# A change to a kernel

A Trainium2 kernel in raw Bass. Each change is traced through the code before it is run; then its result is given, and at the end why.

## The inputs

From the reference program:

~~~python
D_MODEL = 1024
BATCH = 1
SEQ = 256
DEPTH = 1
GRID_W = 64
MEM_LEN = 256
MEM_HEADS = 4
MEM_HEAD_DIM = 128
HEAD_DIM = 64
NA_HEADS = 8
NA_WIN_ROWS = 8
NA_WIN_COLS = 16
DIL_GROUPS = ((128, 1), (512, 4), (2048, 16))
DIL_HEADS_PER_GROUP = 4
DIL_HEADS = DIL_HEADS_PER_GROUP * len(DIL_GROUPS)
DIL_BLOCK = 128
T5_BUCKETS = 32
T5_MAX_DIST = 1024
N_EXPERTS = 32
TOP_K = 4
D_FF = D_MODEL
SWIGLU_ALPHA = 1.702
SWIGLU_LIMIT = 7.0
MOE_BLOCK = 128
RMS_EPS = 1e-6
NEG_INF = -1e30
N_BRANCH = 3
WIDTH_A = NA_HEADS * HEAD_DIM
WIDTH_B = DIL_HEADS * HEAD_DIM
WIDTH_B_OUT = DIL_HEADS_PER_GROUP * HEAD_DIM
WIDTH_C = MEM_HEADS * MEM_HEAD_DIM
IN_COLS = 3 * WIDTH_A + 3 * WIDTH_B + WIDTH_C + N_BRANCH * D_MODEL
kernel_name = "hybrid_gated_na_dilated_mem_moe_encoder"
_drawn_inputs = setup_inputs
def setup_inputs(seed: int = 0) -> dict:
    key = jax.random.key(seed)
    ks = jax.random.split(key, 24)
    f32 = jnp.float32
    nrm = lambda k, shape, s: jax.random.normal(k, shape, f32) * s
    L = DEPTH
    return {
        "x": nrm(ks[0], (BATCH, SEQ, D_MODEL), 1.0),
        "mem": nrm(ks[1], (BATCH, MEM_LEN, D_MODEL), 1.0),
        "attn_norm_g": 1.0 + nrm(ks[2], (L, D_MODEL), 0.02),
        "mem_norm_g": 1.0 + nrm(ks[3], (L, D_MODEL), 0.02),
        "w_in": nrm(ks[4], (L, D_MODEL, IN_COLS), D_MODEL ** -0.5),
        "w_mem_kv": nrm(ks[5], (L, D_MODEL, 2 * WIDTH_C), D_MODEL ** -0.5),
        "na_rpb": nrm(ks[6], (L, NA_HEADS, 2 * NA_WIN_ROWS - 1, 2 * NA_WIN_COLS - 1), 0.2),
        "t5_rel_bias": nrm(ks[7], (T5_BUCKETS, DIL_HEADS), 0.2),
        "w_branch_a": nrm(ks[8], (L, WIDTH_A, D_MODEL), WIDTH_A ** -0.5),
        "w_branch_b": nrm(ks[9], (L, WIDTH_B_OUT, D_MODEL), WIDTH_B_OUT ** -0.5),
        "w_branch_c": nrm(ks[10], (L, WIDTH_C, D_MODEL), WIDTH_C ** -0.5),
        "w_out": nrm(ks[11], (L, D_MODEL, D_MODEL), D_MODEL ** -0.5),
        "ffn_norm_g": 1.0 + nrm(ks[12], (L, D_MODEL), 0.02),
        "router_w": nrm(ks[13], (L, D_MODEL, N_EXPERTS), D_MODEL ** -0.5),
        "router_b": nrm(ks[14], (L, N_EXPERTS), 0.01),
        "expert_w_gate_up": nrm(ks[15], (L, N_EXPERTS, D_MODEL, 2 * D_FF), D_MODEL ** -0.5),
        "expert_b_gate_up": nrm(ks[16], (L, N_EXPERTS, 2 * D_FF), 0.02),
        "expert_w_down": nrm(ks[17], (L, N_EXPERTS, D_FF, D_MODEL), D_FF ** -0.5),
        "expert_b_down": nrm(ks[18], (L, N_EXPERTS, D_MODEL), 0.02),
        "final_norm_g": 1.0 + nrm(ks[19], (D_MODEL,), 0.02),
    }
def setup_inputs(seed=0):
    import zlib
    import numpy as np
    out = dict(_drawn_inputs(seed))
    spreads = {}
    factors = {'mem_norm_g': 5.021,
     'expert_b_gate_up': 5.124,
     'expert_b_down': 5.932,
     'final_norm_g': 8.055,
     'na_rpb': 2.867,
     't5_rel_bias': 6.426,
     'router_b': 3.416}
    for name, (base, spread) in spreads.items():
        noise = np.random.default_rng([zlib.crc32(name.encode()), seed]).standard_normal(out[name].shape)
        drawn = base * np.exp(spread * noise) if base else spread * noise
        out[name] = __import__('jax').numpy.asarray(drawn.astype(out[name].dtype))
    for name, factor in factors.items():
        out[name] = (out[name] * factor).astype(out[name].dtype)
    return out
~~~

## The kernel

This version passes the check below. Parts that the changes do not touch are left out, as marked.

~~~python
import math
from contextlib import ExitStack
import numpy as np
import concourse.bass as bass
from concourse import mybir
F32 = mybir.dt.float32
F32R = mybir.dt.float32r
I32 = mybir.dt.int32
ALU = mybir.AluOpType
ACT = mybir.ActivationFunctionType
AX_X = mybir.AxisListType.X
P = 128
D = 1024
KC = D // P
S = 256
T = S // P
MEM = 256
GRID_W, WIN_COLS, WIN_ROWS = 64, 16, 8
NA_HEADS, HD = 8, 64
DIL = (1, 4, 16)
DIL_WINDOW = (128, 512, 2048)
GROUP_HEADS = 4
DIL_HEADS = GROUP_HEADS * len(DIL)
MEM_HEADS, MEM_HD = 4, 128
T5_BUCKETS, T5_MAX_DIST = 32, 1024
EXPERTS, TOP_K = 32, 4
ALPHA, LIMIT, EPS = 1.702, 7.0, 1e-6
NEG = -1e30
SENTINEL = -3e38
REPLACED = -3.2e38
NO_SLOT = 4096.0
BLK = 64
CHUNK = 2048
RING = 16
FRONT_RING = 6
SPLIT_SLOT = 6
SCORE_SLOT = 10
FRONT_SLOT = 12
FRONT_WORK = 19200
IMAGES = 3
EXPERT_CHUNKS = 12
MAX_OVERFLOW = S * TOP_K // BLK
REL = 2 * S
IMG = 3 * P
SLOTS_W = 256
FRONT = ([("mem", i) for i in range(4)] + [("in", i) for i in (15, 16)] + [("in", i) for i in range(15)]
# ... lines 47 to 50 left out
NF = len(FRONT)
OUT0 = NF - 4
LAST_A, ONLY_B = FRONT.index(("branch_a", 1)), FRONT.index(("branch_b", 0))
PLAIN = [sum(not kind.startswith("branch") for kind, _ in FRONT[:i]) for i in range(NF + 1)]
MERGE_BANK = (6, 7, 2, 3)
UNITS = [("C", 0, 0), ("C", 1, 0)] + [("A", j, 0) for j in range(4)] + [("B", j, g) for j in range(2) for g in range(3)]
NU = len(UNITS)
OUTPUT_OF = [0, 1, 2, 3, 4, 5, 6, 6, 6, 7, 7, 7]
TURN_LAG, PV_LAG = 3, 4
STEP_AFTER = {6: 0, 7: 1, 10: 2, 11: 3, 12: 4, 13: 5, 18: 6, 19: 7, 20: 8, 22: 9, 23: 10, 24: 11, 27: 12, 28: 13, 29: 14,
              30: 15}
T5_STORE_AFTER = 11
STEP_SLOT = {s: i for i, s in STEP_AFTER.items()}
IMAGE_AFTER = {u: 9 if u < 2 + IMAGES else STEP_SLOT[u - IMAGES] + FRONT_RING for u in range(2, NU)}
EARLY_AFTER = {36: (0, 1), 37: (2, 3), 38: (4, 5)}
EARLY = 6
QK_DONE, QKV_DONE = {"C": 6, "A": 10, "B": 18}, {"C": 6, "A": 12, "B": 21}
QKT = {0: 0, 1: 2, 2: 4, 3: 6, 6: 8, 7: 10, 8: 12, 9: 14, 10: 16, 11: 18, 15: 20, 16: 22}
V_COL = {4: 0, 5: 256, 12: 512, 13: 768, 14: 1024}
Q_SCALE = {0: HD ** -0.5, 1: HD ** -0.5, 6: HD ** -0.5, 7: HD ** -0.5, 8: HD ** -0.5,
           15: MEM_HD ** -0.5, 16: MEM_HD ** -0.5}
GATE_BRANCH = {**{i: (0, i - 17) for i in range(17, 21)}, **{i: (1, i - 25) for i in range(25, 29)},
               **{i: (0, i - 21) for i in range(21, 25)}}
def image_rows(u):
    kind, j, g = UNITS[u]
    return 2 * j if kind == "A" else NA_HEADS + g * GROUP_HEADS + 2 * j
def unit_blocks(u):
    kind, j, g = UNITS[u]
    if kind == "A":
        return j, 4 + j, 128 * j
    b = g * 2 + j
    return 8 + b, 14 + b, 512 + 128 * b
PART_PAIRS = ((0, 0), (1, 0), (0, 1))
def output_blocks(o):
    kind, j, _ = UNITS[last_unit_of(o)]
    return {"C": (20 + 2 * j, 2), "A": (j, 1), "B": (16 + j, 1)}[kind]
def last_unit_of(o):
    return max(u for u in range(NU) if OUTPUT_OF[u] == o)
def build(nc, t):
# ... lines 90 to 95 left out
    b_gu = t["expert_b_gate_up"]
    na_rows = t["na_rows"]
    t5_scratch = nc.dram_tensor("t5_scratch", [DIL_HEADS, REL], F32, kind="Internal").ap()
    with ExitStack() as ctx:
        def sb(name, shape, dt=F32):
            return ctx.enter_context(nc.sbuf_tensor(name, shape, dt))
        def sem(name):
            return ctx.enter_context(nc.semaphore(name))
        ident = sb("ident", [P, P])
        earlier = sb("earlier", [P, P])
        ones = sb("ones", [P, P])
        na_mask = sb("na_mask", [P, GRID_W])
# ... lines 108 to 113 left out
        h_at = nc.sbuf_base - 2 * KC * S * 4
        rw = sb("router_w_sb", [P, KC, EXPERTS])
        rb = sb("router_b_sb", [P, EXPERTS])
        stack4 = sb("stack4", [P, EXPERTS])
        sumsq = sb("sumsq", [P, 4, T])
        rstd = sb("rstd", [P, 4, T])
        row_max = sb("row_max", [P, NU, 4])
        neg_max = sb("neg_max", [P, 8, 4])
# ... lines 122 to 126 left out
        FRONT0, MOE0 = FRONT_SLOT * CHUNK, RING * CHUNK
        arena = nc.alloc_sbuf_tensor_at("arena", [P, FRONT0 + FRONT_WORK], F32, offset=base)
        ring = arena[:, 0:RING * CHUNK].rearrange("p (r c) -> p r c", r=RING)
        def split_at(name, at, *dims):
            return nc.alloc_sbuf_tensor_at(name, [P, *dims], F32R, offset=base + 4 * at)
        def area(off, *dims):
            n = int(np.prod(dims))
            assert off + n <= FRONT0 + FRONT_WORK
            flat = arena[:, off:off + n]
            if len(dims) == 2:
                return flat.rearrange("p (a b) -> p a b", a=dims[0])
            if len(dims) == 3:
                return flat.rearrange("p (a b c) -> p a b c", a=dims[0], b=dims[1])
            if len(dims) == 4:
                return flat.rearrange("p (a b c d) -> p a b c d", a=dims[0], b=dims[1], c=dims[2])
            return flat
# ... lines 143 to 149 left out
        onehot = area(FRONT0 + 10496, REL)[0:T5_BUCKETS + 3, :]
# ... lines 151 to 158 left out
        mergedHL = split_at("merged_T_parts", RING * CHUNK, 2, KC, S)
        mHL = split_at("mem_T_parts", FRONT0 + 4352, 2, KC, MEM)
        XT = nc.alloc_sbuf_tensor_at("gathered_T", [P, 2, KC, 2 * BLK], F32, offset=h_at)
        place = [MOE0]
        def moe(*dims):
            at = place[0]
            place[0] += int(np.prod(dims))
            return area(at, *dims)
        brow = moe(2 * D)
        b_dn = moe(D)[0:EXPERTS, :]
        final_g = moe(D)
        iota = moe(D)
        x1T = area(place[0], KC, S)
        P_pair = moe(T, 2 * BLK)
        PW = moe(T, 2 * BLK)
        WT = moe(2, S)
        gate_c, up_c, sig = moe(512), moe(512), moe(512)
        aT = moe(4, P)
        y_sb = moe(512)
        logits, top8, replaced = moe(T, 40), moe(T, 8), moe(T, 40)
        mask, neg_top = moe(T, EXPERTS), moe(T)
        prob, prob_m, w_sum, w_inv, w_sel = moe(T, EXPERTS), moe(T, EXPERTS), moe(T), moe(T), moe(T, EXPERTS)
        keys = moe(T, EXPERTS + 4)
# ... lines 182 to 191 left out
        ps = ctx.enter_context(nc.psum_tensor("ps", [P, 8, 512], F32))
        landed = [sem(f"landed{i}") for i in range(RING)]
        first_in, t5_in_done, consts_in = sem("first_in"), sem("t5_in_done"), sem("consts_in")
# ... lines 195 to 197 left out
        image_in = [sem(f"image_in{i}") for i in range(IMAGES)]
        iota_in, b_dn_in, final_g_in = sem("iota_in"), sem("b_dn_in"), sem("final_g_in")
        branch_evac = sem("branch_evac")
        brow_in = [sem(f"brow_in{i}") for i in range(2)]
        out_saved = sem("out_saved")
        chunk_used = sem("chunk_used")
        gcols_ps, gcols_ok = sem("gcols_ps"), sem("gcols_ok")
# ... lines 205 to 220 left out
        merged_ready = sem("merged_ready")
# ... lines 222 to 228 left out
        gate_ready, gu_drained, sig_ready = sem("gate_ready"), sem("gu_drained"), sem("sig_ready")
# ... lines 230 to 236 left out
        def front_landed(eng, i):
            eng.wait_ge(landed[i % FRONT_RING], 16 * (i // FRONT_RING + 1))
        def ring_slot(c):
            return (c + SCORE_SLOT) % RING
        def front_fills(r):
            return len(range(r, NF, FRONT_RING)) if r < FRONT_RING else 0
        def bcast(ap, axis, n):
            dims = [list(d) for d in ap.ap]
            return bass.AP(ap.tensor, ap.offset, dims[:axis] + [[0, n]] + dims[axis:])
        def reversed_tiles(ap):
            dims = [list(d) for d in ap.ap]
            step, n = dims[-1]
            return bass.AP(ap.tensor, ap.offset + (P - 1) * step, dims[:-1] + [[P * step, n // P], [-step, P]])
        def output_parts(o):
            b, n = output_blocks(o)
            src = ps[:, 4 + o % 2, 0:n * S]
            if UNITS[last_unit_of(o)][0] == "C":
                return qkP[:, b:b + 2, :], mkP[:, b - 20:b - 18, :], src.rearrange("p (h q) -> p h q", h=2)
            low = b + (4 if b < 4 else 2)
            return (qkP[:, b, :].rearrange("p (t q) -> p t q", t=T), qkP[:, low, :].rearrange("p (t q) -> p t q", t=T),
                    reversed_tiles(src))
        @block.sync
        def _(sp):
            def load_weights(e, j, r):
                if j < KC:
                    src = w_gu[bass.ds(e, 1), :, j, :].rearrange("o p c -> (o p) c")
                    dst = ring[:, r, :]
                else:
                    src = w_dn[bass.ds(e, 1), :, 2 * (j - KC):2 * (j - KC) + 2, :].rearrange("o p k c -> (o p) k c")
                    dst = ring[:, r, :].rearrange("p (k c) -> p k c", k=2)
                sp.dma_start(dst, src).then_inc(landed[r], 16)
# ... lines 268 to 305 left out
                    rows, row = (na_rows, row) if row < NA_HEADS else (t5_scratch, row - NA_HEADS)
                    sp.dma_start(image[:, (u - 2) % IMAGES], bass.AP(rows.tensor, row * REL, [[1, P], [REL, 2], [1, IMG]])
                                 ).then_inc(image_in[(u - 2) % IMAGES], 16)
            def load_bias(e, bias_slot):
                sp.dma_start(brow[64 * bias_slot:64 * bias_slot + 1, :], b_gu[0, bass.ds(e, 1), :]
                             ).then_inc(brow_in[bias_slot], 16)
            def load_expert(e, c, bias_slot, wait_for):
                for j in range(EXPERT_CHUNKS):
                    r = ring_slot(c + j)
                    wait_for(j)
                    if j == 0:
                        load_bias(e, bias_slot)
                    load_weights(e, j, r)
            def first_lap(n):
                def wait_for(j):
                    c = EXPERT_CHUNKS * n + j
                    r = ring_slot(c)
                    if j == 0 and n >= 2:
                        sp.wait_ge(chunk_used, NF + EXPERT_CHUNKS * (n - 2) + 1)
                    if c >= RING:
                        sp.wait_ge(chunk_used, NF + c - RING + 1)
                    elif r < FRONT_RING:
                        sp.wait_ge(chunk_used, max(i for i in range(NF) if i % FRONT_RING == r) + 1)
                    elif r < SCORE_SLOT:
                        sp.wait_ge(chunk_used, NF)
                return wait_for
            sp.wait_ge(merged_ready, 4)
            sp.dma_start(iota, bass.AP(t["iota"].tensor, 0, [[0, P], [1, D]])).then_inc(iota_in, 16)
            for j in range(EARLY, EXPERT_CHUNKS):
                if j == EXPERT_CHUNKS - 1:
                    sp.wait_ge(chunk_used, NF)
                    sp.dma_start(b_dn, t["expert_b_down"].rearrange("l e c -> (l e) c")).then_inc(b_dn_in, 16)
                    load_bias(0, 0)
                first_lap(0)(j)
                load_weights(0, j, ring_slot(j))
            sp.dma_start(final_g, bass.AP(t["final_norm_g"].tensor, 0, [[0, P], [1, D]])).then_inc(final_g_in, 16)
            for e in range(1, 4):
                load_expert(e, EXPERT_CHUNKS * e, e % 2, first_lap(e))
            with sp.Fori(1, EXPERTS // 4) as it:
                for q in range(4):
                    def wait_for(j):
                        sp.wait_ge(chunk_used, it * (4 * EXPERT_CHUNKS) + (NF + EXPERT_CHUNKS * q + j - RING + 1))
                    load_expert(it * 4 + q, EXPERT_CHUNKS * q, q % 2, wait_for)
            sp.wait_ge(routed, 1)
            n_over = sp.value_load(ovf[0:1, MAX_OVERFLOW:MAX_OVERFLOW + 1], min_val=0, max_val=MAX_OVERFLOW)
            with sp.If(0 < n_over):
                with sp.Fori(0, MAX_OVERFLOW) as b:
                    with sp.If(b < n_over):
                        e_b = sp.value_load(ovf[0:1, bass.ds(b, 1)], min_val=0, max_val=EXPERTS - 1)
                        def wait_for(j):
                            sp.wait_ge(chunk_used, b * EXPERT_CHUNKS + (NF + EXPERT_CHUNKS * (EXPERTS - 1) + j + 1))
                        load_expert(e_b, 0, 0, wait_for)
            for tt in range(T):
                sp.wait_ge(final_ready, 2 * tt + 2)
                sp.dma_start(t["out"].rearrange("b (t p) d -> (b p) t d", p=P)[:, tt, :], final[:, tt, :]).then_inc(out_saved, 16)
            sp.wait_ge(out_saved, 32)
        @block.gpsimd
        def _(pool):
            pool.wait_ge(mem_in[1], 16)
            pool.dma_start(na_mask[:], t["na_mask"]).then_inc(consts_in, 16)
            pool.dma_start(earlier[:], t["earlier"]).then_inc(consts_in, 16)
            pool.dma_start(stack4[:], t["stack4"]).then_inc(consts_in, 16)
            pool.dma_start(rw[:], t["router_w"].rearrange("l (k p) e -> (l p) k e", p=P)).then_inc(consts_in, 16)
            pool.dma_start(rb[:], bass.AP(t["router_b"].tensor, 0, [[0, P], [1, EXPERTS]])).then_inc(consts_in, 16)
            for i in range(NF):
                front_landed(pool, i)
                for h in range(2):
                    half = slice(h * CHUNK // 2, (h + 1) * CHUNK // 2)
                    pool.wait_ge(high_ready, 2 * i + h + 1)
                    last = nc.gpsimd.tensor_tensor(wHL[:, i % 2, 1, half], ring[:, i % FRONT_RING, half],
                                                   wHL[:, i % 2, 0, half].bitcast(F32), ALU.subtract)
                last.then_inc(low_ready, 1)
            pool.wait_ge(rstd_ready, 1)
            for tt in range(T):
                last = nc.gpsimd.tensor_scalar(xn[:, tt, :], x[:, tt, :], rstd[:, 2, tt:tt + 1], None, ALU.mult)
            last.then_inc(normed, 1)
        @block.tensor
        def _(pe):
            def mm(out, lhsT, rhs, start, stop, **kw):
                return nc.tensor.matmul(out, lhsT, rhs, start=start, stop=stop, **kw)
            def turn(src, m, first_bank):
                pe.wait_ge(normed, m + 1)
                for k in range(KC):
                    for tt in range(T):
                        last = nc.tensor.transpose(ps[:, first_bank + k // 2, (k % 2) * S + tt * P:(k % 2) * S + (tt + 1) * P],
                                                   src[:, tt, k * P:(k + 1) * P], ident[:])
                    if k % 2:
                        last.then_inc(turned, 1)
# ... lines 394 to 450 left out
            def turn_x1(s):
                pe.wait_ge(front_evac, PLAIN[OUT0 + s + 1])
                for k in range(2):
                    for tt in range(T):
                        last = nc.tensor.transpose(ps[:, 2 + s, k * S + tt * P:k * S + (tt + 1) * P],
                                                   x[:, tt, (2 * s + k) * P:(2 * s + k + 1) * P], ident[:])
                last.then_inc(x1_turned, 1)
            def router_part(s):
                pe.wait_ge(x1T_dve if s % 2 else x1T_act, s // 2 + 1)
                for k in range(2):
                    last = mm(ps[32 * s:32 * s + EXPERTS, 6, 0:S], rw[:, 2 * s + k, :], x1T[:, 2 * s + k, :], k == 0, k == 1)
                return last
            def parts_of_chunk(i, a, k, kc):
                if a == 0 and k % (kc // 2) == 0:
                    pe.wait_ge(high_ready, 2 * i + 1 + k // (kc // 2))
                if a == 2 and k == 0:
                    pe.wait_ge(low_ready, i + 1)
            def turn_merged(q):
                pe.wait_ge(merged_ready, q + 1)
                for k in range(2):
                    for tt in range(T):
                        last = nc.tensor.transpose(ps[:, MERGE_BANK[q], k * S + tt * P:k * S + (tt + 1) * P],
                                                   xn[:, tt, (2 * q + k) * P:(2 * q + k + 1) * P], ident[:])
                last.then_inc(turned, 1)
# ... lines 475 to 540 left out
                if ONLY_B < i < OUT0:
                    turn_merged(i - ONLY_B - 1)
            turn_x1(3)
            pe.wait_ge(consts_in, 80)
            for c in range(4):
                last = router_part(c)
            last.then_inc(parts_ps, 1)
# ... lines 548 to 558 left out
            def gather_half(half, width, bank=3):
                for k in range(4):
                    for tt in range(T):
                        last = mm(ps[:, bank, k * P:k * P + width], xn[:, tt, (4 * half + k) * P:(4 * half + k + 1) * P],
                                  P_pair[:, tt, 0:width], tt == 0, tt == T - 1)
                last.then_inc(gathered, 1)
            def scatter(by_bank=None):
                for tt in range(T):
                    for hn in range(2):
                        if by_bank and tt + hn:
                            last.then_inc(by_bank, 1)
                        last = mm(ps[:, 4 + 2 * tt + hn, :], WT_of[0][64 * hn:64 * hn + 64, tt * P:(tt + 1) * P],
                                  y_sb[64 * hn:64 * hn + 64, :], False, False, skip_group_check=True)
                if by_bank:
                    last.then_inc(by_bank, 1)
            WT_of = [None]
            def bias_rows(n, bias_slot, bias_fill):
                pe.wait_ge(brow_in[bias_slot], bias_fill)
                pe.wait_ge(gu_drained, n + 1)
                for b in range(2):
                    for h in range(2):
                        mm(ps[64 * h:64 * h + 64, b, :], ones[64 * bias_slot:64 * bias_slot + 1, 0:BLK],
                           brow[64 * bias_slot:64 * bias_slot + 1, b * D + 512 * h:b * D + 512 * (h + 1)], True, False)
            def expert(n, c, fills, wt_slot, xt, xt_fill, gather, next_bias, wait_rows=None, one_wt=False):
                def slot(j):
                    return ring_slot(c + j)
                def chunk_landed(j):
                    pe.wait_ge(landed[slot(j)], (fills + ((c + j) // RING + 1 + front_fills(slot(j)))) * 16)
                if wait_rows:
                    wait_rows()
                for k in range(KC):
                    chunk_landed(k)
                    for b in range(2):
                        for h in range(2):
                            last = mm(ps[64 * h:64 * h + 64, b, :], xt[:, k, :],
                                      ring[:, slot(k), b * D + 512 * h:b * D + 512 * (h + 1)], False, k == KC - 1)
                    last.then_inc(chunk_used, 1)
                    if k == 3:
                        if WT_of[0] is not None:
                            pe.wait_ge(y_ready, n)
                        if one_wt:
                            scatter()
                        pe.wait_ge(PW_ready, n + 1)
                        for tt in range(T):
                            last = nc.tensor.transpose(ps[:, 3, tt * P:(tt + 1) * P], PW[:, tt, :], ident[:])
                        last.then_inc(WT_ps, 1)
                if WT_of[0] is None:
                    open_sums()
                elif not one_wt:
                    scatter()
                WT_of[0] = WT[:, wt_slot, :]
                gather()
                pe.wait_ge(act_ready, n + 1)
                for f in range(4):
                    last = nc.tensor.transpose(ps[:, 2, f * P:(f + 1) * P], sig[:, f * P:(f + 1) * P], ident[:])
                last.then_inc(aT_ps, 1)
                if next_bias:
                    next_bias()
                pe.wait_ge(aT_ready, n + 1)
                pe.wait_ge(XT_ready, xt_fill)
                for j in range(KC, EXPERT_CHUNKS):
                    chunk_landed(j)
                    for kk in range(2):
                        k = 2 * (j - KC) + kk
                        for hn in range(2):
                            last = mm(ps[64 * hn:64 * hn + 64, 3, :], aT[:, k % 4, BLK * (k // 4):BLK * (k // 4) + BLK],
                                      ring[:, slot(j), kk * D + 512 * hn:kk * D + 512 * (hn + 1)],
                                      k == 0, k == KC - 1)
                    last.then_inc(chunk_used, 1)
# ... lines 628 to 631 left out
            def open_sums():
                pe.wait_ge(wT_ok, 1)
                pe.wait_ge(b_dn_in, 16)
                for tt in range(T):
                    for hn in range(2):
                        mm(ps[:, 4 + 2 * tt + hn, :], wT_sel[:, tt * P:(tt + 1) * P], b_dn[:, 512 * hn:512 * (hn + 1)],
                           True, False, skip_group_check=True)
# ... lines 639 to 642 left out
            def four_experts(it, last_four=False):
                for q in range(4):
                    n = it * 4 + q
                    def gather():
                        pe.wait_ge(P_ready, it * 2 + (q // 2 + 2))
                        pe.wait_ge(WT_ready, n + 1)
                        gather_half(q % 2, 2 * BLK)
                    def wait_rows():
                        pe.wait_ge(XT_ready, n + 2)
                    def next_bias():
                        bias_rows(n + 1, (q + 1) % 2, (it * 2 + ((q + 1) // 2 + 1)) * 16)
                    expert(n, EXPERT_CHUNKS * q, it * 3, q % 2,
                           XT[:, q // 2, :, BLK * (q % 2):BLK * (q % 2) + BLK], n + 3, gather,
                           None if last_four and q == 3 else next_bias, None if q % 2 else wait_rows)
            bias_rows(0, 0, 16)
            four_experts(0)
            with pe.Fori(1, EXPERTS // 4 - 1) as it:
                four_experts(it)
            four_experts(EXPERTS // 4 - 1, True)
            n_over = pe.value_load(ovf[0:1, MAX_OVERFLOW:MAX_OVERFLOW + 1], min_val=0, max_val=MAX_OVERFLOW)
            with pe.If(0 < n_over):
                with pe.Fori(0, MAX_OVERFLOW) as b:
                    with pe.If(b < n_over):
# ... lines 666 to 670 left out
                            gather_half(half, BLK)
                        pe.wait_ge(XT_ready, b * 2 + (EXPERTS + 4))
                        WT_of[0] = WT[:, 1, :]
                        bias_rows(n, 0, (b + (EXPERTS // 2 + 1)) * 16)
                        expert(n, 0, b + EXPERTS * EXPERT_CHUNKS // RING, 1, XT[:, 0, :, 0:BLK], b * 2 + (EXPERTS + 4),
                               lambda: pe.wait_ge(WT_ready, n + 1), None, one_wt=True)
            pe.wait_ge(y_ready, EXPERTS)
            with pe.If(0 < n_over):
# ... lines 679 to 682 left out
        def _(act):
            def square_sums(src, junk, m, arrive=None):
                for tt in range(T):
                    if arrive:
                        act.wait_ge(arrive[tt], 16)
                    last = nc.scalar.activation(junk[:, tt, :], src[:, tt, :], ACT.Square, accum_out=sumsq[:, m, tt:tt + 1])
                last.then_inc(sq_done, 1)
                act.wait_ge(sq_done, m + 1)
                nc.scalar.activation(rstd[:, m, :], sumsq[:, m, :], ACT.Sqrt, scale=1.0 / D, bias=eps[:, 0:1]
                                     ).then_inc(std_ready, 1)
            def high_of_turned(parts, turn_no, gain, banks, first=0):
                for q, bank in enumerate(banks, first):
                    act.wait_ge(turned, 4 * turn_no + q + 1)
                    if gain is None:
                        last = nc.scalar.copy(parts[:, 0, 2 * q:2 * q + 2, :], ps[:, bank, :].rearrange("p (k t) -> p k t", k=2))
                    else:
                        for k in (2 * q, 2 * q + 1):
                            last = nc.scalar.mul(parts[:, 0, k, :], ps[:, bank, (k % 2) * S:(k % 2 + 1) * S],
                                                 g_cols[:, gain * KC + k:gain * KC + k + 1])
                    last.then_inc(h_high, 1)
            def high_part(i):
                front_landed(act, i)
                if i >= 2:
                    act.wait_ge(chunk_used, i - 1)
                for h in range(2):
                    half = slice(h * CHUNK // 2, (h + 1) * CHUNK // 2)
                    nc.scalar.copy(wHL[:, i % 2, 0, half], ring[:, i % FRONT_RING, half]).then_inc(high_ready, 1)
# ... lines 710 to 718 left out
            def exps(u):
                kind, j, g = UNITS[u]
                o = OUTPUT_OF[u]
                act.wait_ge(max_ready, o + 1)
                for hh in range(2):
                    for tt in range(T):
                        p = scores[:, u % 4, hh, tt, :]
                        last = nc.scalar.activation(p, p, ACT.Exp, bias=neg_max[:, o, 2 * hh + tt:2 * hh + tt + 1],
                                                    accum_out=exp_sum[:, u, 2 * hh + tt:2 * hh + tt + 1])
                last.then_inc(exp_done, 1)
# ... lines 729 to 793 left out
                    last.then_inc(x1T_act, 1)
            act.wait_ge(sums_ready, 1)
            nc.scalar.activation(rstd[:, 2, :], sumsq[:, 2, :], ACT.Sqrt, scale=1.0 / D, bias=eps[:, 0:1]).then_inc(std_ready, 1)
            act.wait_ge(top_ready, 1)
            for tt in range(T):
                last = nc.scalar.activation(prob[:, tt, :], logits[:, tt, 0:EXPERTS], ACT.Exp, bias=neg_top[:, tt:tt + 1])
            last.then_inc(probs_exp, 1)
            def move_gathered(half, xt, width, count_before, bank=3):
                act.wait_ge(gathered, count_before + 1)
                for k in range(4):
                    c = 4 * half + k
                    last = nc.scalar.mul(xt[:, c, 0:width], ps[:, bank, k * P:k * P + width],
                                         g_cols[:, 2 * KC + c:2 * KC + c + 1])
                last.then_inc(XT_ready, 1)
            for half in range(2):
                move_gathered(half, XT[:, 0], 2 * BLK, half, 3 - half)
            def expert(n, wt_slot, gathered_next):
                act.wait_ge(WT_ps, n + 2)
                nc.scalar.copy(WT[:, wt_slot, :], ps[:, 3, 0:S]).then_inc(WT_ready, 1)
                act.wait_ge(gate_ready, n + 1)
                nc.scalar.activation(sig, gate_c, ACT.Sigmoid, scale=ALPHA).then_inc(sig_ready, 1)
                gathered_next()
                act.wait_ge(chunk_used, NF + EXPERT_CHUNKS * (n + 1))
                nc.scalar.copy(y_sb, ps[:, 3, :]).then_inc(y_ready, 1)
# ... lines 818 to 843 left out
        def _(dve):
            vec = nc.vector
            links = [0]
            def link(i):
                links[0] += 1
                i.then_inc(dve_chain, 1)
                dve.wait_ge(dve_chain, links[0])
            def normalise(src, dst, m):
                dve.wait_ge(std_ready, m + 1)
                link(vec.reciprocal(rstd[:, m, :], rstd[:, m, :]))
                for tt in range(T):
                    last = vec.tensor_scalar(dst[:, tt, :], src[:, tt, :], rstd[:, m, tt:tt + 1], None, ALU.mult)
                last.then_inc(normed, 1)
# ... lines 857 to 869 left out
            def merge(y, gate_buf, lo, width, add):
                m, g = xn[:, :, lo:lo + width], gates[:, gate_buf, :, lo:lo + width]
                if not add:
                    return vec.tensor_tensor(m, g, y, ALU.mult)
                link(vec.tensor_tensor(g, g, y, ALU.mult))
                return vec.tensor_tensor(m, m, g, ALU.add)
# ... lines 876 to 890 left out
            for i, (kind, n) in enumerate(FRONT):
# ... lines 892 to 920 left out
                if i in STEP_AFTER:
                    s = STEP_AFTER[i]
                    if s < NU:
# ... lines 924 to 927 left out
                        if kind_u != "C":
                            b = (s - 2) % IMAGES
                            dve.wait_ge(image_in[b], 16 * ((s - 2) // IMAGES + 1))
                            if kind_u == "A":
                                dve.wait_ge(consts_in, 80)
                                im = image[:, b].rearrange("p h (r c) -> p (h r) c", c=GRID_W)
                                link(vec.tensor_tensor(im, im, bcast(na_mask[:], 1, 2 * IMG // GRID_W), ALU.add))
                        for tt in range(T):
# ... lines 936 to 1006 left out
            vec.tensor_copy(wT_sel, ps[0:EXPERTS, 1, 0:S]).then_inc(wT_ok, 1)
            def gather_matrix(col, width, slots):
                for tt in range(T):
                    last = vec.tensor_scalar(P_pair[:, tt, col:col + width], slots, keys_at[0][:, tt, keys_at[1]], None,
                                             ALU.is_equal)
                return last
            keys_at = [keys, slice(0, 1)]
            dve.wait_ge(iota_in, 16)
            gather_matrix(0, BLK, iota[:, 0:BLK])
            keys_at[1] = slice(1, 2)
            gather_matrix(BLK, BLK, iota[:, 0:BLK]).then_inc(P_ready, 1)
            link(vec.tensor_scalar(extra, count, float(BLK), None, ALU.is_gt))
            for lim in (2 * BLK, 3 * BLK):
                link(vec.tensor_scalar(tmp_a[:, 0, :], count, float(lim), None, ALU.is_gt))
                link(vec.tensor_tensor(extra, extra, tmp_a[:, 0, :], ALU.add))
# ... lines 1022 to 1030 left out
            link(vec.tensor_scalar(ovf_f, ovf_f, float(EXPERTS - 1), None, ALU.min))
            link(vec.tensor_copy(ovf[:, 0:MAX_OVERFLOW], ovf_f))
            vec.tensor_copy(ovf[:, MAX_OVERFLOW:], ends[:, EXPERTS - 1:EXPERTS]).then_inc(routed, 1)
            def expert(n, key_tile, slots, e):
                dve.wait_ge(WT_ps, n + 1)
                for tt in range(T):
                    last = vec.tensor_scalar(PW[:, tt, :].rearrange("p (a s) -> p a s", a=2), bcast(slots, 1, 2),
                                             key_tile[:, tt, e], w_sel[:, tt, e], ALU.is_equal, ALU.mult)
                last.then_inc(PW_ready, 1)
                dve.wait_ge(chunk_used, NF + EXPERT_CHUNKS * n + KC)
                vec.tensor_scalar(gate_c, ps[:, 0, :], LIMIT, None, ALU.min).then_inc(gate_ready, 1)
                vec.tensor_scalar(up_c, ps[:, 1, :], -LIMIT, LIMIT, ALU.max, ALU.min).then_inc(gu_drained, 1)
                dve.wait_ge(gate_ready, n + 1)
                dve.wait_ge(gu_drained, n + 2)
                vec.scalar_tensor_tensor(up_c, up_c, 1.0, gate_c, ALU.add, ALU.mult).then_inc(prod_ready, 1)
                dve.wait_ge(prod_ready, n + 1)
                dve.wait_ge(sig_ready, n + 1)
                vec.tensor_tensor(sig, up_c, sig, ALU.mult).then_inc(act_ready, 1)
                dve.wait_ge(aT_ps, n + 1)
                vec.tensor_copy(aT, ps[:, 2, :].rearrange("p (f s) -> p f s", f=4)).then_inc(aT_ready, 1)
            with dve.Fori(0, EXPERTS // 4) as it:
                for q in range(4):
# ... lines 1053 to 1056 left out
                            keys_at[1] = bass.ds(n + (2 + a), 1)
                            last = gather_matrix(BLK * a, BLK, iota[:, 0:BLK])
                        last.then_inc(P_ready, 1)
                    expert(n, keys, iota[:, 0:BLK], bass.ds(n, 1))
            dve.wait_ge(routed, 1)
            n_over = dve.value_load(ovf[0:1, MAX_OVERFLOW:MAX_OVERFLOW + 1], min_val=0, max_val=MAX_OVERFLOW)
            with dve.If(0 < n_over):
                with dve.Fori(0, MAX_OVERFLOW) as b:
                    with dve.If(b < n_over):
                        e_b = dve.value_load(ovf[0:1, bass.ds(b, 1)], min_val=0, max_val=EXPERTS - 1)
                        slots = iota[:, bass.ds(b * BLK, BLK)]
                        dve.wait_ge(gathered, b * 2 + (EXPERTS + 2))
                        keys_at[0], keys_at[1] = okeys, bass.ds(e_b, 1)
                        gather_matrix(0, BLK, slots).then_inc(P_ready, 1)
                        expert(b + EXPERTS, okeys, slots, bass.ds(e_b, 1))
            for b in range(2 * T):
                tt, cols = b // 2, slice(512 * (b % 2), 512 * (b % 2) + 512)
                dve.wait_ge(sums_done, b + 1)
# ... lines 1075 to 1083 left out
def t5_bucket(rel):
    half = T5_BUCKETS // 2
    exact = half // 2
    n = np.abs(rel)
    large = exact + (np.log(np.maximum(n, 1).astype(np.float32) / exact) / math.log(T5_MAX_DIST / exact)
                     * (half - exact)).astype(np.int32)
    return np.where(rel > 0, half, 0) + np.where(n < exact, n, np.minimum(large, half - 1))
def constants():
    rel = np.arange(REL) - (S - 1)
    onehot = np.zeros((T5_BUCKETS + 3, REL), np.float32)
    onehot[t5_bucket(rel), np.arange(REL)] = 1.0
# ... lines 1095 to 1097 left out
    group = np.zeros((3, DIL_HEADS), np.float32)
# ... lines 1099 to 1101 left out
    start = np.clip(col - WIN_COLS // 2, 0, GRID_W - WIN_COLS)
    ok = (col[None] >= start[:, None]) & (col[None] < start[:, None] + WIN_COLS)
    na_mask = np.tile(np.where(ok, 0.0, NEG).astype(np.float32), (P // GRID_W, 1))[::-1].copy()
    return {"bucket_onehot": onehot, "group_of_head": group, "na_mask": na_mask, "ident": np.eye(P, dtype=np.float32),
            "stack4": np.tile(np.eye(EXPERTS, dtype=np.float32), (4, 1)),
            "earlier": np.triu(np.ones((P, P), np.float32), 1), "iota": np.arange(D, dtype=np.float32)}
_DIRECT = ["x", "mem", "w_in", "w_mem_kv", "t5_rel_bias", "w_branch_a", "w_branch_b", "w_branch_c", "w_out", "router_w",
           "router_b", "expert_w_gate_up", "expert_b_gate_up", "expert_w_down", "expert_b_down", "final_norm_g"]
def kernel(**inputs):
# ... lines 1111 to 1123 left out
    t = {n: nc.dram_tensor(f"in_{n}", a.shape, mybir.dt.from_np(a.dtype), kind="ExternalInput").ap()
         for n, a in arrays.items()}
    t["out"] = nc.dram_tensor("out_0", (1, S, D), F32, kind="ExternalOutput").ap()
# ... lines 1127 to 1130 left out
~~~

## The check

Each version is built for the chip and then run in the instruction-level simulator with its race detector on. The run must end, and the outputs must be finite and agree with the reference within bounds. A version can fail by a data race, a semaphore race, a deadlock, NaN or inf, wrong values, a read of memory that it has not written, or a refusal by the build. The simulator fills memory that was never written with NaN and refuses most reads of bytes that still belong to an earlier tile.

## Change 1, to the kernel above

~~~diff
--- before.py
+++ after.py
@@ -115,6 +115,7 @@
         rw = sb("router_w_sb", [P, KC, EXPERTS])
         rb = sb("router_b_sb", [P, EXPERTS])
         stack4 = sb("stack4", [P, EXPERTS])
+        pick_raw = sb("pick_raw", [P, 2, EXPERTS + 1])
         sumsq = sb("sumsq", [P, 4, T])
         rstd = sb("rstd", [P, 4, T])
         row_max = sb("row_max", [P, NU, 4])
@@ -159,12 +160,15 @@
         mergedHL = split_at("merged_T_parts", RING * CHUNK, 2, KC, S)
         mHL = split_at("mem_T_parts", FRONT0 + 4352, 2, KC, MEM)
         XT = nc.alloc_sbuf_tensor_at("gathered_T", [P, 2, KC, 2 * BLK], F32, offset=h_at)
+        bias_raw = nc.alloc_sbuf_tensor_at("bias_raw", [P, 2, 512], F32, offset=h_at + 4 * 2 * KC * 2 * BLK)
+        bias_parts = nc.alloc_sbuf_tensor_at("bias_parts", [P, 2, 512], F32R, offset=h_at + 4 * (2 * KC * 2 * BLK + 2 * 512))
         place = [MOE0]
         def moe(*dims):
             at = place[0]
             place[0] += int(np.prod(dims))
             return area(at, *dims)
-        brow = moe(2 * D)
+        pick = split_at("pick", place[0], 2, 2 * BLK)
+        moe(2 * 2 * BLK)
         b_dn = moe(D)[0:EXPERTS, :]
         final_g = moe(D)
         iota = moe(D)
@@ -198,7 +202,7 @@
         image_in = [sem(f"image_in{i}") for i in range(IMAGES)]
         iota_in, b_dn_in, final_g_in = sem("iota_in"), sem("b_dn_in"), sem("final_g_in")
         branch_evac = sem("branch_evac")
-        brow_in = [sem(f"brow_in{i}") for i in range(2)]
+        bias_in, bias_high, bias_ready, pick_ready = sem("bias_in"), sem("bias_high"), sem("bias_ready"), sem("pick_ready")
         out_saved = sem("out_saved")
         chunk_used = sem("chunk_used")
         gcols_ps, gcols_ok = sem("gcols_ps"), sem("gcols_ok")
@@ -306,22 +310,21 @@
                     rows, row = (na_rows, row) if row < NA_HEADS else (t5_scratch, row - NA_HEADS)
                     sp.dma_start(image[:, (u - 2) % IMAGES], bass.AP(rows.tensor, row * REL, [[1, P], [REL, 2], [1, IMG]])
                                  ).then_inc(image_in[(u - 2) % IMAGES], 16)
-            def load_bias(e, bias_slot):
-                sp.dma_start(brow[64 * bias_slot:64 * bias_slot + 1, :], b_gu[0, bass.ds(e, 1), :]
-                             ).then_inc(brow_in[bias_slot], 16)
-            def load_expert(e, c, bias_slot, wait_for):
+            def load_bias():
+                for part in range(2):
+                    for h in range(2):
+                        row = EXPERTS * (2 * part + h)
+                        sp.dma_start(bias_raw[row:row + EXPERTS], b_gu[0].rearrange("e (b h c) -> h e b c", b=2, h=2)[h]
+                                     ).then_inc(bias_in, 16)
+            def load_expert(e, c, wait_for):
                 for j in range(EXPERT_CHUNKS):
                     r = ring_slot(c + j)
                     wait_for(j)
-                    if j == 0:
-                        load_bias(e, bias_slot)
                     load_weights(e, j, r)
             def first_lap(n):
                 def wait_for(j):
                     c = EXPERT_CHUNKS * n + j
                     r = ring_slot(c)
-                    if j == 0 and n >= 2:
-                        sp.wait_ge(chunk_used, NF + EXPERT_CHUNKS * (n - 2) + 1)
                     if c >= RING:
                         sp.wait_ge(chunk_used, NF + c - RING + 1)
                     elif r < FRONT_RING:
@@ -335,17 +338,19 @@
                 if j == EXPERT_CHUNKS - 1:
                     sp.wait_ge(chunk_used, NF)
                     sp.dma_start(b_dn, t["expert_b_down"].rearrange("l e c -> (l e) c")).then_inc(b_dn_in, 16)
-                    load_bias(0, 0)
                 first_lap(0)(j)
+                if j == 8:
+                    sp.wait_ge(chunk_used, OUT0)
+                    load_bias()
                 load_weights(0, j, ring_slot(j))
             sp.dma_start(final_g, bass.AP(t["final_norm_g"].tensor, 0, [[0, P], [1, D]])).then_inc(final_g_in, 16)
             for e in range(1, 4):
-                load_expert(e, EXPERT_CHUNKS * e, e % 2, first_lap(e))
+                load_expert(e, EXPERT_CHUNKS * e, first_lap(e))
             with sp.Fori(1, EXPERTS // 4) as it:
                 for q in range(4):
                     def wait_for(j):
                         sp.wait_ge(chunk_used, it * (4 * EXPERT_CHUNKS) + (NF + EXPERT_CHUNKS * q + j - RING + 1))
-                    load_expert(it * 4 + q, EXPERT_CHUNKS * q, q % 2, wait_for)
+                    load_expert(it * 4 + q, EXPERT_CHUNKS * q, wait_for)
             sp.wait_ge(routed, 1)
             n_over = sp.value_load(ovf[0:1, MAX_OVERFLOW:MAX_OVERFLOW + 1], min_val=0, max_val=MAX_OVERFLOW)
             with sp.If(0 < n_over):
@@ -354,7 +359,7 @@
                         e_b = sp.value_load(ovf[0:1, bass.ds(b, 1)], min_val=0, max_val=EXPERTS - 1)
                         def wait_for(j):
                             sp.wait_ge(chunk_used, b * EXPERT_CHUNKS + (NF + EXPERT_CHUNKS * (EXPERTS - 1) + j + 1))
-                        load_expert(e_b, 0, 0, wait_for)
+                        load_expert(e_b, 0, wait_for)
             for tt in range(T):
                 sp.wait_ge(final_ready, 2 * tt + 2)
                 sp.dma_start(t["out"].rearrange("b (t p) d -> (b p) t d", p=P)[:, tt, :], final[:, tt, :]).then_inc(out_saved, 16)
@@ -365,6 +370,7 @@
             pool.dma_start(na_mask[:], t["na_mask"]).then_inc(consts_in, 16)
             pool.dma_start(earlier[:], t["earlier"]).then_inc(consts_in, 16)
             pool.dma_start(stack4[:], t["stack4"]).then_inc(consts_in, 16)
+            pool.dma_start(pick_raw[:], t["pick"]).then_inc(consts_in, 16)
             pool.dma_start(rw[:], t["router_w"].rearrange("l (k p) e -> (l p) k e", p=P)).then_inc(consts_in, 16)
             pool.dma_start(rb[:], bass.AP(t["router_b"].tensor, 0, [[0, P], [1, EXPERTS]])).then_inc(consts_in, 16)
             for i in range(NF):
@@ -541,7 +547,7 @@
                 if ONLY_B < i < OUT0:
                     turn_merged(i - ONLY_B - 1)
             turn_x1(3)
-            pe.wait_ge(consts_in, 80)
+            pe.wait_ge(consts_in, 96)
             for c in range(4):
                 last = router_part(c)
             last.then_inc(parts_ps, 1)
@@ -572,13 +578,9 @@
                 if by_bank:
                     last.then_inc(by_bank, 1)
             WT_of = [None]
-            def bias_rows(n, bias_slot, bias_fill):
-                pe.wait_ge(brow_in[bias_slot], bias_fill)
-                pe.wait_ge(gu_drained, n + 1)
+            def bias_rows(pick_slot, first=True):
                 for b in range(2):
-                    for h in range(2):
-                        mm(ps[64 * h:64 * h + 64, b, :], ones[64 * bias_slot:64 * bias_slot + 1, 0:BLK],
-                           brow[64 * bias_slot:64 * bias_slot + 1, b * D + 512 * h:b * D + 512 * (h + 1)], True, False)
+                    mm(ps[:, b, :], pick[:, pick_slot, :], bias_parts[:, b, :], first, False, skip_group_check=True)
             def expert(n, c, fills, wt_slot, xt, xt_fill, gather, next_bias, wait_rows=None, one_wt=False):
                 def slot(j):
                     return ring_slot(c + j)
@@ -591,9 +593,14 @@
                     for b in range(2):
                         for h in range(2):
                             last = mm(ps[64 * h:64 * h + 64, b, :], xt[:, k, :],
-                                      ring[:, slot(k), b * D + 512 * h:b * D + 512 * (h + 1)], False, k == KC - 1)
+                                      ring[:, slot(k), b * D + 512 * h:b * D + 512 * (h + 1)], WT_of[0] is None and k == 0,
+                                      k == KC - 1, skip_group_check=True)
                     last.then_inc(chunk_used, 1)
                     if k == 3:
+                        if WT_of[0] is None:
+                            pe.wait_ge(bias_ready, 1)
+                            pe.wait_ge(pick_ready, 1)
+                            bias_rows(0, False)
                         if WT_of[0] is not None:
                             pe.wait_ge(y_ready, n)
                         if one_wt:
@@ -650,15 +657,14 @@
                     def wait_rows():
                         pe.wait_ge(XT_ready, n + 2)
                     def next_bias():
-                        bias_rows(n + 1, (q + 1) % 2, (it * 2 + ((q + 1) // 2 + 1)) * 16)
+                        pe.wait_ge(gu_drained, n + 2)
+                        pe.wait_ge(pick_ready, n + 2)
+                        bias_rows((q + 1) % 2)
                     expert(n, EXPERT_CHUNKS * q, it * 3, q % 2,
                            XT[:, q // 2, :, BLK * (q % 2):BLK * (q % 2) + BLK], n + 3, gather,
                            None if last_four and q == 3 else next_bias, None if q % 2 else wait_rows)
-            bias_rows(0, 0, 16)
-            four_experts(0)
-            with pe.Fori(1, EXPERTS // 4 - 1) as it:
-                four_experts(it)
-            four_experts(EXPERTS // 4 - 1, True)
+            for it in range(EXPERTS // 4):
+                four_experts(it, it == EXPERTS // 4 - 1)
             n_over = pe.value_load(ovf[0:1, MAX_OVERFLOW:MAX_OVERFLOW + 1], min_val=0, max_val=MAX_OVERFLOW)
             with pe.If(0 < n_over):
                 with pe.Fori(0, MAX_OVERFLOW) as b:
@@ -671,7 +677,9 @@
                             gather_half(half, BLK)
                         pe.wait_ge(XT_ready, b * 2 + (EXPERTS + 4))
                         WT_of[0] = WT[:, 1, :]
-                        bias_rows(n, 0, (b + (EXPERTS // 2 + 1)) * 16)
+                        pe.wait_ge(pick_ready, b + (EXPERTS + 2))
+                        pe.wait_ge(gu_drained, n + 1)
+                        bias_rows(1)
                         expert(n, 0, b + EXPERTS * EXPERT_CHUNKS // RING, 1, XT[:, 0, :, 0:BLK], b * 2 + (EXPERTS + 4),
                                lambda: pe.wait_ge(WT_ready, n + 1), None, one_wt=True)
             pe.wait_ge(y_ready, EXPERTS)
@@ -794,6 +802,8 @@
                     last.then_inc(x1T_act, 1)
             act.wait_ge(sums_ready, 1)
             nc.scalar.activation(rstd[:, 2, :], sumsq[:, 2, :], ACT.Sqrt, scale=1.0 / D, bias=eps[:, 0:1]).then_inc(std_ready, 1)
+            act.wait_ge(bias_in, 64)
+            nc.scalar.copy(bias_parts[:], bias_raw[:]).then_inc(bias_high, 1)
             act.wait_ge(top_ready, 1)
             for tt in range(T):
                 last = nc.scalar.activation(prob[:, tt, :], logits[:, tt, 0:EXPERTS], ACT.Exp, bias=neg_top[:, tt:tt + 1])
@@ -929,7 +939,7 @@
                             b = (s - 2) % IMAGES
                             dve.wait_ge(image_in[b], 16 * ((s - 2) // IMAGES + 1))
                             if kind_u == "A":
-                                dve.wait_ge(consts_in, 80)
+                                dve.wait_ge(consts_in, 96)
                                 im = image[:, b].rearrange("p h (r c) -> p (h r) c", c=GRID_W)
                                 link(vec.tensor_tensor(im, im, bcast(na_mask[:], 1, 2 * IMG // GRID_W), ALU.add))
                         for tt in range(T):
@@ -1015,6 +1025,10 @@
             gather_matrix(0, BLK, iota[:, 0:BLK])
             keys_at[1] = slice(1, 2)
             gather_matrix(BLK, BLK, iota[:, 0:BLK]).then_inc(P_ready, 1)
+            dve.wait_ge(bias_high, 1)
+            lows = slice(2 * EXPERTS, 4 * EXPERTS)
+            vec.tensor_copy(pick[:, 0, :].rearrange("p (h s) -> p h s", h=2), bcast(pick_raw[:, :, 0], 2, BLK)).then_inc(pick_ready, 1)
+            vec.tensor_tensor(bias_parts[lows], bias_raw[lows], bias_parts[lows].bitcast(F32), ALU.subtract).then_inc(bias_ready, 1)
             link(vec.tensor_scalar(extra, count, float(BLK), None, ALU.is_gt))
             for lim in (2 * BLK, 3 * BLK):
                 link(vec.tensor_scalar(tmp_a[:, 0, :], count, float(lim), None, ALU.is_gt))
@@ -1031,12 +1045,17 @@
             link(vec.tensor_scalar(ovf_f, ovf_f, float(EXPERTS - 1), None, ALU.min))
             link(vec.tensor_copy(ovf[:, 0:MAX_OVERFLOW], ovf_f))
             vec.tensor_copy(ovf[:, MAX_OVERFLOW:], ends[:, EXPERTS - 1:EXPERTS]).then_inc(routed, 1)
-            def expert(n, key_tile, slots, e):
+            def pick_rows(pick_slot, e):
+                vec.tensor_copy(pick[:, pick_slot, :].rearrange("p (h s) -> p h s", h=2),
+                                bcast(pick_raw[:, :, bass.ds(e, 1)].rearrange("p h o -> p (h o)"), 2, BLK)).then_inc(pick_ready, 1)
+            def expert(n, key_tile, slots, e, pick_next=None):
                 dve.wait_ge(WT_ps, n + 1)
                 for tt in range(T):
                     last = vec.tensor_scalar(PW[:, tt, :].rearrange("p (a s) -> p a s", a=2), bcast(slots, 1, 2),
                                              key_tile[:, tt, e], w_sel[:, tt, e], ALU.is_equal, ALU.mult)
                 last.then_inc(PW_ready, 1)
+                if pick_next is not None:
+                    pick_rows(pick_next, n + 1)
                 dve.wait_ge(chunk_used, NF + EXPERT_CHUNKS * n + KC)
                 vec.tensor_scalar(gate_c, ps[:, 0, :], LIMIT, None, ALU.min).then_inc(gate_ready, 1)
                 vec.tensor_scalar(up_c, ps[:, 1, :], -LIMIT, LIMIT, ALU.max, ALU.min).then_inc(gu_drained, 1)
@@ -1057,7 +1076,7 @@
                             keys_at[1] = bass.ds(n + (2 + a), 1)
                             last = gather_matrix(BLK * a, BLK, iota[:, 0:BLK])
                         last.then_inc(P_ready, 1)
-                    expert(n, keys, iota[:, 0:BLK], bass.ds(n, 1))
+                    expert(n, keys, iota[:, 0:BLK], bass.ds(n, 1), (q + 1) % 2)
             dve.wait_ge(routed, 1)
             n_over = dve.value_load(ovf[0:1, MAX_OVERFLOW:MAX_OVERFLOW + 1], min_val=0, max_val=MAX_OVERFLOW)
             with dve.If(0 < n_over):
@@ -1068,6 +1087,7 @@
                         dve.wait_ge(gathered, b * 2 + (EXPERTS + 2))
                         keys_at[0], keys_at[1] = okeys, bass.ds(e_b, 1)
                         gather_matrix(0, BLK, slots).then_inc(P_ready, 1)
+                        pick_rows(1, e_b)
                         expert(b + EXPERTS, okeys, slots, bass.ds(e_b, 1))
             for b in range(2 * T):
                 tt, cols = b // 2, slice(512 * (b % 2), 512 * (b % 2) + 512)
@@ -1102,7 +1122,10 @@
     start = np.clip(col - WIN_COLS // 2, 0, GRID_W - WIN_COLS)
     ok = (col[None] >= start[:, None]) & (col[None] < start[:, None] + WIN_COLS)
     na_mask = np.tile(np.where(ok, 0.0, NEG).astype(np.float32), (P // GRID_W, 1))[::-1].copy()
-    return {"bucket_onehot": onehot, "group_of_head": group, "na_mask": na_mask, "ident": np.eye(P, dtype=np.float32),
+    pick = np.zeros((2, 2, EXPERTS, 2, EXPERTS + 1), np.float32)
+    for h in range(2):
+        pick[:, h, np.arange(EXPERTS), h, np.arange(EXPERTS)] = 1.0
+    return {"pick": pick.reshape(P, 2, EXPERTS + 1), "bucket_onehot": onehot, "group_of_head": group, "na_mask": na_mask, "ident": np.eye(P, dtype=np.float32),
             "stack4": np.tile(np.eye(EXPERTS, dtype=np.float32), (4, 1)),
             "earlier": np.triu(np.ones((P, P), np.float32), 1), "iota": np.arange(D, dtype=np.float32)}
 _DIRECT = ["x", "mem", "w_in", "w_mem_kv", "t5_rel_bias", "w_branch_a", "w_branch_b", "w_branch_c", "w_out", "router_w",
~~~

### Trace

**Step 1. The hunks in order.**
- New SBUF tensor `pick_raw` [P, 2, 33].
- `bias_raw` and `bias_parts` are placed behind `XT` at `h_at`. `brow = moe(2 * D)` goes. `pick` (F32R) takes `place[0]`, followed by `moe(2 * 2 * BLK)`.
- Semaphores: `brow_in` goes; `bias_in`, `bias_high`, `bias_ready`, `pick_ready` come.
- sync: four bias loads once, at j == 8. Per-expert bias loads and the `j == 0 and n >= 2` wait go.
- gpsimd: a sixth constant load. Waits of 80 become 96.
- tensor: `bias_rows` is one M=128 matmul per bank 0 and 1. Expert 0 starts its own group. The loop over fours is unrolled.
- scalar: the high copy into `bias_parts`.
- vector: `pick` slot 0, low bias parts, `pick_rows` per expert and per overflow block.
- constants: the `pick` array.

**Step 2. The region at `h_at`.** It begins at `nc.sbuf_base - 2 * KC * S * 4`, so it has 16384 bytes. `XT` takes 2·8·128 = 2048 floats, 8192 bytes. `bias_raw` takes bytes 8192 to 12288 and `bias_parts` 12288 to 16384, an exact fit.
Could the bias DMA land while the front still reads that region? FRONT has 4 mem chunks, 2 + 15 in chunks and, by `GATE_BRANCH`, 12 gate chunks, 33 so far. The branch widths 512, 256, 512 give 2 + 1 + 2 = 5 chunks, and w_out 4. So NF = 42 and OUT0 = 38, in keeping with `EARLY_AFTER` keys 36 to 38. At j = 8, r = (8+10)%16 = 2, and `first_lap(0)` waits for the largest i with i%6 == 2, which is 38, so `chunk_used >= 39`. The added wait for 38 is already met. Every in chunk is used by then, so this place is ordered.

**Step 3. Bias layout.** `"e (b h c) -> h e b c"` with b=2, h=2 gives c=512, at offset b·1024 + 512h, the offset the removed code read. Rows 32·(2·part + h) + e match `pick[:, h, e, h, e]` reshaped to 128 rows. Parts 0 and 1 both load raw bias. ACT rounds all rows to F32R, and DVE replaces rows 64 to 127 with raw minus high. Their sum through the selector restores the bias. Four DMAs give 64, and `act.wait_ge(bias_in, 64)` is the full count, which the Trainium skill's DMA page requires.

**Step 4. The arena after the shrink.** `MOE0 = RING * CHUNK` = 32768 floats. Both `arena` and `split_at` are placed from `base`, and `mergedHL` sits at `RING * CHUNK` with 2·8·256 = 4096 floats: [32768, 36864). Its low part is [34816, 36864).

Offsets before: `brow` [32768, 34816), `b_dn` [34816, 35840), `final_g` [35840, 36864), `iota` [36864, 37888), `x1T` [37888, 39936).
Offsets after: `pick` [32768, 33024), `b_dn` [33024, 34048), `final_g` [34048, 35072), `iota` [35072, 36096), `x1T` [36096, 38144).

So `iota` used to begin exactly at the end of `mergedHL`. It now lies wholly inside the low part, and `x1T` overlaps its last 768 floats.

**Step 5. Who orders the `iota` write?** Could its wait cover the last use of `mergedHL`? The lines are
`sp.wait_ge(merged_ready, 4)`
`sp.dma_start(iota, ...).then_inc(iota_in, 16)`.
`merged_ready` reaching 4 is also what permits `turn_merged(3)`: `pe.wait_ge(merged_ready, q + 1)` with q = 3. Only after that transpose does `turned` advance, only then can the last quarter of `mergedHL` be written, and only then can the w_out products (i = 38 to 41) read all of it. The DMA therefore becomes eligible before those accesses.

Could an earlier wait on the sync queue hold it back? The next waits on that queue ask for `chunk_used` 37 (j = 6, i = 36) and 38 (j = 7). The full NF wait comes only at `j == EXPERT_CHUNKS - 1`. Front chunk 41 needs ring slot 5, freed by chunk 35. The left-out sync lines come before this, yet a wait there for the end of all w_out products would precede and empty the meaning of these printed ones. No printed line orders the DMA after the parts' writes and reads.

**Step 6. What collides.** Low part k starts at 34816 + 256k, so `iota` [35072, 36096) is exactly k = 1 to 4 of all 128 partitions. The DMA writes them while another engine writes low parts (`low_of_turned` is partly left out) and the PE reads them for w_out. The DMA completes only into `iota_in`, which DVE awaits at `dve.wait_ge(iota_in, 16)`, far behind the front. Neither direction is ordered. If the DMA wins, the low parts overwrite `iota`. If it loses, w_out multiplies by integers.

**Step 7. `x1T`.** `turn_x1(s)` waits for `front_evac` of `PLAIN[OUT0 + s + 1]`, and the evacuation writes `x1T` at 36096 + 512s. For s = 0 that is [36096, 36608), low k = 5 and 6, while later w_out chunks still need `mergedHL`. `turn_x1(3)` after the loop suggests earlier ones sit inside it. This is a second clash, though its placement is left out.

**Step 8. Three other tiles: `b_dn`, `final_g` and `pick`.** `b_dn` is loaded after `sp.wait_ge(chunk_used, NF)`, and `final_g` comes later on the same queue. `pick` is first written after DVE waits `bias_high`; ACT issues that copy behind its wait on `sums_ready`. The bias load itself awaits only 39, but DVE's `pick` write also follows `wT_ok` and routing, which need the w_out results. These stay clear.

**Step 9. Counts.** `pick_ready` is 1 from slot 0, and expert n adds one, giving n + 2, what `next_bias` awaits. At n = 31, column 32 exists and is zero. After 32 experts it is 33, and overflow b awaits b + 34, met by `pick_rows(1, e_b)`. Six pool loads give 96.

**Step 10. PSUM.** Expert 0 starts with M=64 at partitions 0 and 64, disjoint quadrants, which sets the written bits on both halves. `bias_rows(0, False)` then adds. Later experts start with M=128, which clears all four quadrants of the bank, after `gu_drained` n + 2. The removed first `gu_drained` wait leaves expert 0 behind `XT_ready >= 2`, which follows `P_ready`, issued after DVE's `wT_sel` read of bank 1. That holds by DVE's in-order queue.

**Step 11. Weighing.** The counts, selector and accumulation hold. Shrinking the first tile from 2048 to 256 floats moves `iota` under `mergedHL`, with a DMA gated only by `merged_ready`. The clash is unordered on every schedule, and the race detector should meet it during w_out, before any output can be compared. The `x1T` overlap points the same way. Wrong values would be the second candidate.

Verdict before the run: it fails with a data race (chance of passing: 4 in 100).

### Result

The version failed with a data race.

~~~text
RaceCondition: Single-core race (core 0)
WRITE(arena_49) without proper synchronization with prior op READ(merged_T_parts_53) which is PE instruction #1950, but this WRITE is only synchronized with PE instructions through #1938. The current op is SDMA packets on HWDGE queue of SP (qSPDynamicHW) engines 0,1,2,3,4,5,6,7,8,9,10,11,12,13,14,15 (#67 on engine 0).
Prior Instruction I-3274 :  PE Matmult out=[dt.float32@ps_set+512:[[4096, 128], [1, 256]]] in=[dt.float32r@w_parts_50_set+256:[[8192, 128], [1, 256]], dt.float32r@merged_T_parts_53_set+2304:[[4096, 128], [1, 128]]] start_tensor_calc=False stop_tensor_calc=False tile_size=(128, 128) tile_position=(0, 0) 
Current Instruction I-177 :  SP DMACopy wait:S[merged_ready]>=4 out=[dt.float32@arena_49_set+35072:[[43776, 128], [1, 1024]]] in=[dt.float32@in_iota_set:[[0, 128], [1, 1024]]] queue=qSPDynamicHW mode=Copy oob_is_err=True cce_op=AluOpType.bypass single_packet=False ant_dge_precooked=True  update:S[iota_in]+=16
~~~

## Trying a fix

Steps 4 to 6 found this fault: the `arena` write at 35072 is `iota`; the read at `merged_T_parts`+2304 is 32768 + 2304 = 35072, low part 1. Reserving the removed 2048 floats also cures step 7's `x1T` overlap; delaying the DMA would not.

~~~diff
--- before.py
+++ after.py
@@ -169,5 +169,5 @@
             return area(at, *dims)
         pick = split_at("pick", place[0], 2, 2 * BLK)
-        moe(2 * 2 * BLK)
+        moe(2 * D)
         b_dn = moe(D)[0:EXPERTS, :]
         final_g = moe(D)
~~~

With 2048 floats reserved, `iota` starts at 36864, exactly where `mergedHL` ends, and `x1T` at 37888; all later arena offsets equal those of the version that passed, so the arena total does not grow. `pick` keeps its place, written after routing. The remaining risk is a fault that the race hid: the bias parts, the `pick_ready` counts, or expert 0 entering banks 0 and 1 without the former `gu_drained` wait. Steps 8 to 10 find these sound, so passing is likely. Chance of passing: 85 in 100.

The patched version passed the check.

The run confirms that the race is gone and that no second fault appears in the simulator; the patched version was not run on a chip. The patch cures the overlap at its source, for `iota` and `x1T` alike, and adds no wait. It gives up the 1792 arena floats that the smaller tile would have freed, and leaves the rest of the change standing.

## Why change 1 failed

Where no drain or barrier stands between them, as here, only a semaphore wait orders a DMA against an engine's accesses; that rests on the code and on the Trainium skill's DMA page. Before the change no wait guarded this boundary: `brow`, `b_dn` and `final_g`, 2048 + 1024 + 1024 floats, placed `iota` exactly at the end of `mergedHL`. A chip could be harmed too (not run): the products could read integers, or late low parts could overwrite `iota`.

The trace in hindsight. The forecast before the first run was right, by the real cause. Steps 4 to 6 decided it, and the message bears out both the offset and the wait. Recounted and found to hold: NF = 42, OUT0 = 38, the waits for 37, 38 and 39, the 768-float overlap of `x1T` with the low part, and `pick_ready` 33, then b + 34.

Step 7's second clash rests on the place of the first `turn_x1` calls, which is left out; the patched version has no such overlap, with `x1T` at 37888. Steps 6 and 10 lean partly on left-out lines, the low-part writes and the first gather. Step 6 is wrong to call `low_of_turned` partly left out: no line of it is printed. Step 10 argues for bank 1 alone, so the try's sentence that steps 8 to 10 find the entry into banks 0 and 1 sound goes too far; the last reader of bank 0 before expert 0 is not printed. The pass supports the counts, the bias selector and the accumulation of steps 3, 9 and 10, in the simulator only; it bears on the overflow counts only if the drawn inputs reach an overflow block, which is not shown.

To carry over. When a tile in a bump-allocated area changes size or is removed, recompute the offset of every tile after it against fixed-offset tensors that share the bytes. For each pair that now overlaps, check that the first write of the one used later is ordered after the last use of the other.
